# A change to a kernel

A Trainium2 kernel in raw Bass. Each change is traced through the code before it is run; then its result is given, and at the end why.

## The inputs

From the reference program:

~~~python
D_MODEL = 1024
BATCH = 1
SEQ = 256
DEPTH = 2
HEAD_DIM = 64
MLA_HEADS = D_MODEL // 2 // HEAD_DIM
MLA_NOPE = 64
MLA_ROPE = 32
MLA_QK = MLA_NOPE + MLA_ROPE
MLA_V = HEAD_DIM
Q_LORA = 3 * D_MODEL // 8
KV_LORA = D_MODEL // 4
ROPE_THETA = 10000.0
Q_BLOCK = 128
DIL_HEADS = D_MODEL // 2 // HEAD_DIM
DIL_HD = HEAD_DIM
DIL_PATTERNS = ((128, 1), (512, 4), (2048, 16))
DIL_Q_BLOCK = 64
N_BUCKETS = 32
MAX_DIST = 1024
MIX_WIDTH = MLA_HEADS * MLA_V + DIL_HEADS * DIL_HD
IN_SPLITS = (Q_LORA, KV_LORA, MLA_ROPE, DIL_HEADS * DIL_HD, DIL_HEADS * DIL_HD, DIL_HEADS * DIL_HD)
IN_WIDTH = sum(IN_SPLITS)
D_FF = 2816
CONV_W = 3
EPS = 1e-6
GRID_W = 64
CTX_LEN = 256
ATTN_W = D_MODEL // 2
N_Q_HEADS = ATTN_W // HEAD_DIM
N_KV_HEADS = max(1, N_Q_HEADS // 4)
GQA_GROUP = N_Q_HEADS // N_KV_HEADS
KV_W = N_KV_HEADS * HEAD_DIM
ROPE_AXIS_DIM = HEAD_DIM // 2
FOURIER_W = D_MODEL // 4
FOURIER_GROUPS = 4
FOURIER_GROUP_DIM = FOURIER_W // FOURIER_GROUPS
HYENA_BANDS = 16
def setup_inputs(seed=0):
    out = dict(first_inputs(seed))
    for name, value in second_inputs(seed + 1).items():
        if name != "x":
            out[name + "_2"] = value
    return out
def setup_inputs(seed=0):
    import zlib
    import numpy as np
    out = dict(_drawn_inputs(seed))
    spreads = {}
    factors = {'attn_norm': 7.655,
     'g_cq': 8.0,
     'g_ckv': 8.0,
     'g_mla_q': 8.0,
     'g_mla_k': 8.0,
     'g_dil_q': 8.0,
     'g_dil_k': 8.0,
     'conv_b': 5.238,
     'g_pre_mix_2': 3.54,
     'g_post_mix_2': 16.594,
     'g_post_ffn_2': 20.339,
     'g_q_2': 8.0,
     'g_k_2': 8.0,
     'b_hy_conv_2': 30.431,
     'hy_b1_2': 6.263,
     'hy_fr1_2': 8.0,
     'hy_b2_2': 4.174,
     'hy_fr2_2': 8.0,
     'b_ffn_conv_2': 7.129,
     'g_pre_ffn_2': 3.62}
    for name, (base, spread) in spreads.items():
        noise = np.random.default_rng([zlib.crc32(name.encode()), seed]).standard_normal(out[name].shape)
        drawn = base * np.exp(spread * noise) if base else spread * noise
        out[name] = jnp.asarray(drawn.astype(out[name].dtype))
    for name, factor in factors.items():
        out[name] = (out[name] * factor).astype(out[name].dtype)
    return out
~~~

## The kernel

This version passes the check below. Parts that the changes do not touch are left out, as marked.

~~~python
from contextlib import ExitStack
import numpy as np
import concourse.bass as bass
from concourse import mybir
F32 = mybir.dt.float32
I32 = mybir.dt.int32
FR = mybir.dt.float32r
ALU = mybir.AluOpType
ACT = mybir.ActivationFunctionType
AX_X = mybir.AxisListType.X
P = 128
SEQ, D, L = 256, 1024, 2
KD = D // P
NT = SEQ // P
HEADS, HD, MQK, ROPE = 8, 64, 96, 32
# ... lines 16 to 83 left out
    row, col = np.repeat(np.arange(4), 64), np.tile(np.arange(64), 4)
# ... lines 85 to 89 left out
def build(nc, A, out, known):
    ctx = ExitStack()
    def sb(name, shape, dt=F32):
        return ctx.enter_context(nc.sbuf_tensor(name, shape, dt))
    def sem(name):
        return ctx.enter_context(nc.semaphore(name))
    with ctx:
# ... lines 97 to 105 left out
        scr = sb("scr", [P, 9 * 512])
# ... lines 107 to 109 left out
        mx = sb("mx", [P, 16])
        den = sb("den", [P, 16])
        rden = sb("rden", [P, 16])
# ... lines 113 to 125 left out
        gq2 = sb("gq2", [P, L, 2, HD])
        cs2 = sb("cs2", [P, 2, NT, 32])
        def w_at(off, *shape):
            n = int(np.prod(shape))
            v = W[:, off:off + n]
            names = "abcde"[:len(shape)]
            return v.rearrange("p (%s) -> p %s" % (" ".join(names), " ".join(names)),
                               **{c: s for c, s in zip(names[:-1], shape[:-1])}) if len(shape) > 1 else v
# ... lines 134 to 141 left out
        stage = w_at(8192, NGRP, P)
        toep = w_at(0, HEADS, TOEP)
        rcs = w_at(3072, 2, NT, 16)
# ... lines 145 to 150 stand in the diff
        dT = w_at(14464, 8, SEQ)
        act1 = w_at(11648, NJ, SEQ)
        sqd = w_at(14464, 8, SEQ)
# ... lines 154 to 157 left out
        foud = w_at(3072, 2, P)
        KFL = [w_at(3328 + 1024 * l, 2, 2, HYW) for l in range(L)]
        gg = w_at(5376, 2, D)
# ... lines 161 to 166 stand in the diff
        sqb = w_at(T0 + 7168, 4, 10, HD)
        act2 = w_at(T0, NJ, 512)
        mixo = w_at(T0, 4, D)
        raw_h = w_at(T0 + 4096, 2, KD, P)
# ... lines 171 to 179 left out
        V_full = sem("V_full")
        V_free = sem("V_free")
        S_full = sem("S_full")
        S_free = sem("S_free")
# ... lines 184 to 188 left out
        exp_done = sem("exp_done")
# ... lines 190 to 199 left out
        ident_in = sem("ident_in")
        latent_norm = sem("latent_norm")
        mla_heads = sem("mla_heads")
# ... lines 203 to 209 stand in the diff
        rows_in = sem("rows_in")
        rows_normalised = sem("rows_normalised")
        silu_done = sem("silu_done")
# ... lines 213 to 218 left out
        vector_step = sem("vector_step")
        x_in = sem("x_in")
        SEM = {"act_split": act_split, "feat_high": feat_high, "feat_split": feat_split, "piece_high": piece_high,
               "piece_split": piece_split, "V_full": V_full, "V_free": V_free, "S_full": S_full, "S_free": S_free, "block2_in":
               block2_in, "centre_tap": centre_tap, "cond_silu": cond_silu, "dil_heads": dil_heads,
               "exp_done": exp_done, "ffn_act": ffn_act, "filter_abs": filter_abs, "filter_ready":
               filter_ready, "gain1_in": gain1_in, "gate_diag": gate_diag, "gqa_heads": gqa_heads,
# ... lines 226 to 232 stand in the diff
               "table_out": table_out, "table_spread": table_spread, "vector_step": vector_step, "x_in":
               x_in}
        FULL = {"V": V_full, "S": S_full}
        FREE = {"V": V_free, "S": S_free}
# ... lines 237 to 240 left out
        def mark(cat, *key, by=1):
            count[cat] = count.get(cat, 0) + by
            marks[(cat,) + key] = count[cat]
            if cat in ("V_free", "S_free"):
                marks[(cat,) + key] = marks[("n", cat[0]) + key] + 1
            return by
        def at(cat, *key):
            return known.get((cat,) + key, 1)
        def bank(kind, *key):
            n = known.get(("n", kind) + key, 0)
            return (PSV if kind == "V" else PSS)[:, n % 4, :]
# ... lines 252 to 256 left out
        def sc(i):
            return S2[:, (i % 2) * 512:(i % 2) * 512 + 512]
        def probs(i):
            return S2[:, 1024 + (i % 3) * 512:1536 + (i % 3) * 512]
        def pT(i):
            return S2[:, 2560 + (i % 4) * 512:3072 + (i % 4) * 512]
        def cbuf(i):
            return S2[:, (i % 8) * 512:(i % 8) * 512 + 512]
        def col(name, k, rows=P):
# ... lines 266 to 349 left out
        def slot_view(i):
            kin, n, _ = chunks[i]
# ... lines 352 to 383 left out
        diag = w_at(T0 + 9984, KD, P)
# ... lines 385 to 391 left out
        def units_block1():
            u = []
            for h in range(8):
                r = slice(64 * (h % 2), 64 * (h % 2) + 64)
# ... lines 396 to 408 stand in the diff
            for t in range(NT):
                for h in range(8):
                    g = h // 4
# ... lines 412 to 427 stand in the diff
        SQD = float(np.sqrt(D))
        FILTER_AT = {2 * (5 * l + p) + 1: (l, p) for l in range(L) for p in range(5)}
        def size(ap):
            n = 1
# ... lines 432 to 437 stand in the diff
            nth = {"V": 0, "S": 0}
            chunk_n = [0]
            piece_n = [0]
# ... lines 441 to 448 left out
            def mm(o, a, b, start=True, stop=True):
                return pe.matmul(o, a, b, start=start, stop=stop, skip_group_check=True)
# ... lines 451 to 477 left out
            def transposes(kind, key, pairs, rows=P):
                b = open_(kind, *key)
                for k, (src, cols) in enumerate(pairs):
                    ins = pe.transpose(b[0:src.shape[-1], cols], src, ident[0:rows, 0:rows])
                    if k < len(pairs) - 1:
                        settle(ins)
                ins.then_inc(FULL[kind], mark(kind + "_full", *key))
# ... lines 485 to 519 left out
            def project_split(tiles, ns, key, kinds="VS", off=0, tail=False):
                banks = [(t, kinds[t % 2], open_(kinds[t % 2], *key, t), n) for t, n in zip(tiles, ns)]
                for bank_, q, w in piece_order(banks, KD // 2, tail):
                    t, kind, b, n = bank_
                    for k in range(2):
                        c = slice(off + t * P, off + (t + 1) * P)
# ... lines 526 to 529 left out
            def tile_split(ntok, *key):
                w = piece()
                b = open_("V", *key)
                for k in range(KD):
                    ins = mm3(b[:, 0:ntok], (w[0][:, k, :], w[1][:, k, :]), (hH[:, k, 0:ntok], hL[:, k, 0:ntok]), k == 0, k == KD - 1)
                ins.then_inc(V_full, mark("V_full", *key))
# ... lines 536 to 542 stand in the diff
                        pe.wait_ge(V_free, at("V_free", ph, "qkT", 1, 2))
                        pe.wait_ge(S_free, at("S_free", ph, "qkT", 1, 3))
                    if i < n:
                        u = units[i]
                        kind = "V" if u["bias"] is not None else "S"
                        b = open_(kind, ph, "score", i)
                        for k, (q, ky, cols) in enumerate(u["scores"]):
# ... lines 550 to 570 stand in the diff
                for i in range(len(cs) + 1 if cs else 0):
                    modulation_step(l, cs, i)
            def modulation_step(l, cs, i):
# ... lines 574 to 576 left out
                if i < len(cs):
                    b = open_("V", "modrow", l, cs[i])
                    for h in range(2):
                        w = chunk()
                        for k in range(4):
                            ins = mm(b[32 * k:32 * k + 32, :], csil[:, 4 * h + k, :], w[:, k, :], h == 0, h == 1)
# ... lines 583 to 595 left out
            def hyena_filter(l, part):
                ph = ("filter", l)
                hw1, hw2, hw3 = hws[l]
                if part == 0:
                    pe.wait_ge(block2_in, at("block2_in", "all"))
                    mm(open_("V", ph, "h1")[0:64, 0:SEQ], hw1, zt).then_inc(V_full, mark("V_full", ph, "h1"))
                if part == 1:
                    pe.wait_ge(sine_done, at("sine_done", ph, 1))
                    mm(open_("V", ph, "h2")[0:64, 0:SEQ], hw2, h1[0:64, :]).then_inc(V_full, mark("V_full", ph, "h2"))
                if part == 2:
                    pe.wait_ge(sine_done, at("sine_done", ph, 2))
                    for t in range(NT):
                        mm(open_("V", ph, "h3", t), h2[0:64, t * P:(t + 1) * P], hw3).then_inc(V_full, mark("V_full", ph, "h3", t))
# ... lines 609 to 637 left out
            for l in range(L):
# ... lines 639 to 654 left out
                for base, kin, n in ((0, 3, 384), (3, 2, 512)):
                    pe.wait_ge(V_free, at("V_free", ph, "lat", base, 0))
                    pe.wait_ge(S_free, at("S_free", ph, "lat", base, 1))
# ... lines 658 to 665 left out
                if l == 0:
                    pe.wait_ge(table_spread, at("table_spread", "all"))
                    for h in range(HEADS):
                        src = bands[0][:, h, :] if h < 5 else bands[5][:, h - 5, :]
                        ins = mm(open_("VS"[h % 2], "band", h)[:, 0:TOEP], flip, src)
# ... lines 671 to 673 left out
                for t in range(NT):
                    for g in range(2):
                        transposes("VS"[g], (ph, "dT", t, g),
                                   [(dqk[:, t, 8 * g + 2 * k:8 * g + 2 * k + 2, :].rearrange("p a b -> p (a b)"),
                                     slice(k * P, k * P + P)) for k in range(4)])
                def mla_transposes(t):
                    pe.wait_ge(mla_heads, at("mla_heads", ph))
                    for g in range(4):
                        transposes("VS"[g % 2], (ph, "qkT", t, g), [(qk[:, t, 4 * g + k, :], slice(k * P, k * P + P)) for k in range(4)])
# ... lines 683 to 689 stand in the diff
                have_features(ph + ("ffn",), range(NT))
                ffn(ph, SEQ, range(NT), act1)
            for l in range(L):
# ... lines 693 to 696 left out
                def gate_rows(which):
                    for v in range(nt // 2):
                        pe.wait_ge(gate_diag, at("gate_diag", ph, which, v))
                        for h in range(2):
                            b = open_("V", ph, "gate", which, v, h)
                            for k in range(4):
                                ins = mm(b[:, k * P:(k + 1) * P], ones[:, :], diag[:, 4 * h + k, :])
# ... lines 704 to 712 left out
                for s in range(nt // 2):
# ... lines 714 to 718 left out
                    pe.wait_ge(S_free, at("S_free", ph, "fl", s, 1))
# ... lines 720 to 723 left out
                    pe.wait_ge(S_free, at("S_free", ph, "fd", s))
# ... lines 725 to 748 left out
                for t in range(4):
                    if t < nt:
                        transposes("V", (ph, "bqT", t), [(bqk[:, t, 2 * k:2 * k + 2, :].rearrange("p a b -> p (a b)"),
                                                          slice(k * P, k * P + P)) for k in range(4)])
                    transposes("S", (ph, "bkT", t), [(bqk[:, t, 8:10, :].rearrange("p a b -> p (a b)"), slice(0, P))])
# ... lines 754 to 760 stand in the diff
                to_features(ph + ("ffn",), range(nt), 1, MOD2[l]["ffn"])
                gate_rows(1)
                have_features(ph + ("ffn",), range(nt))
                ffn(ph, ntok, range(nt), act2)
                modulation(1, MOD2[l]["end"])
        def parameter_rows(eng, half):
            eng.wait_ge(ones_written, at("ones_written", "all"))
            n = 0
            for name, rows in COLS:
                dims = " ".join("abc"[:len(A[name].shape)])
                w = 64 if name in HALF else P
                src = A[name].rearrange(f"{dims} -> ({dims})").rearrange("(r n) -> r n", n=w)
                r = 0
                while r < rows:
                    g, p0 = divmod(COL[name] + r, P)
                    k = min(rows - r, P - p0)
                    for c in range(0, P, w):
                        n += 1
                        if n % 2 == half:
                            eng.dma_start(stage[p0:p0 + k, g, c:c + w], src[r:r + k, :]).then_inc(rows_in, mark("rows_in", "all", by=16))
                    r += k
        @block.sync
        def _(sp):
# ... lines 784 to 787 left out
            for i, (kin, n, parts) in enumerate(chunks):
# ... lines 789 to 795 left out
                for (ks, cs), src in parts:
                    sp.dma_start(v[:, ks, cs], src).then_inc(loaded[i % SLOTS], 16)
# ... lines 798 to 823 left out
        def _(gp):
# ... lines 825 to 871 left out
            gp.wait_ge(residual_updated, at("residual_updated", ("b2", L - 1), "ffn", 1))
            for t in range(NT):
                load(out[0, t * P:(t + 1) * P, :], xs[:, t, :], "out_stored", "all")
            gp.wait_ge(out_stored, at("out_stored", "all"))
        @block.vector
        def _(v):
            steps = [0]
            newest = [x_in, at("x_in", "all")]
            def step():
                steps[0] += 1
                mark("vector_step", steps[0])
                return 1
            def told(cat, *key):
                by = mark(cat, *key)
                newest[0], newest[1] = SEM[cat], marks[(cat,) + key]
                return by
            def wrap(x, k, r):
                v.tensor_scalar(k, x, INV2PI, MAGIC, ALU.mult, ALU.add).then_inc(vector_step, step())
                v.wait_ge(vector_step, steps[0])
                v.tensor_scalar(k, k, MAGIC, None, ALU.subtract).then_inc(vector_step, step())
                v.wait_ge(vector_step, steps[0])
                src = x
                for c in (C1, C2, C3):
                    v.scalar_tensor_tensor(r, k, -c, src, ALU.mult, ALU.add).then_inc(vector_step, step())
                    v.wait_ge(vector_step, steps[0])
                    src = r
                return v.tensor_scalar(r, r, PI_IN, -PI_IN, ALU.min, ALU.max)
            def rms(dst, sums, n, scale=None):
# ... lines 900 to 904 left out
                v.tensor_scalar(x, sums, n * EPS, None, ALU.add).then_inc(vector_step, step())
                v.wait_ge(vector_step, steps[0])
                v.tensor_scalar(t.bitcast(I32), x.bitcast(I32), 1, None, ALU.logical_shift_right).then_inc(vector_step, step())
                v.wait_ge(vector_step, steps[0])
                v.tensor_scalar(y.bitcast(I32), t.bitcast(I32), -1.0, 1597463007.0, ALU.mult, ALU.add).then_inc(vector_step, step())
                v.wait_ge(vector_step, steps[0])
                for _ in range(3):
                    v.tensor_tensor(t, y, y, ALU.mult).then_inc(vector_step, step())
                    v.wait_ge(vector_step, steps[0])
                    v.scalar_tensor_tensor(t, t, -0.5, x, ALU.mult, ALU.mult).then_inc(vector_step, step())
                    v.wait_ge(vector_step, steps[0])
                    v.scalar_tensor_tensor(y, t, 1.5, y, ALU.add, ALU.mult).then_inc(vector_step, step())
                    v.wait_ge(vector_step, steps[0])
                if scale is not None:
                    v.tensor_scalar(dst, dst, scale, None, ALU.mult).then_inc(vector_step, step())
# ... lines 920 to 929 left out
            def split_out(dst, src, cat, *key):
                k, c = dst
                v.tensor_copy(hH[:, k, c], src).then_inc(vector_step, step())
                v.wait_ge(vector_step, steps[0])
                return v.tensor_tensor(hL[:, k, c], src, hH[:, k, c].bitcast(F32), ALU.subtract).then_inc(SEM[cat], told(cat, *key))
            def to_features(ph, tiles, gain, shift=None, mod=(0, ()), before=None):
                tiles = list(tiles)
                for i in range(len(tiles) + 2):
# ... lines 938 to 949 left out
                    if 1 <= i <= len(tiles):
# ... lines 951 to 955 left out
                        for k in range(4):
                            o, src = raw_h[:, t % 2, k, :], b[:, k * P:(k + 1) * P]
                            if shift:
                                ins = v.tensor_scalar(o, src, gain(k, t), shift(k, t), ALU.mult, ALU.add)
                            else:
                                ins = v.tensor_scalar(o, src, gain(k, t), None, ALU.mult)
                        ins.then_inc(V_free, told("V_free", ph, "hT", t))
                    if i >= 2:
                        t = tiles[i - 2]
                        c = slice(t * P, (t + 1) * P)
# ... lines 966 to 969 left out
            def add_down(ph):
                def add(t):
                    if t >= NT:
                        return
                    for h in range(2):
                        v.wait_ge(FULL["VS"[t]], at("VS"[t] + "_full", ph, "down", t, h))
                        b = bank("VS"[t], ph, "down", t, h)
                        x = xs[:, t, h * 512:(h + 1) * 512]
                        v.tensor_tensor(x, x, b[:, :], ALU.add).then_inc(FREE["VS"[t]], told("VS"[t] + "_free", ph, "down", t, h))
# ... lines 979 to 1023 stand in the diff
                s = ntok // SEQ
                bv_, cv = (x.rearrange("p (s n) -> p s n", s=s) for x in (b[:, 0:ntok], c))
                if first:
                    return v.scalar_tensor_tensor(cv[:, :, 1:SEQ], bv_[:, :, 0:SEQ - 1], w0, cv[:, :, 1:SEQ], ALU.mult, ALU.add)
                return v.scalar_tensor_tensor(cv[:, :, 0:SEQ - 1], bv_[:, :, 1:SEQ], w2, cv[:, :, 0:SEQ - 1], ALU.mult, ALU.add)
# ... lines 1029 to 1031 left out
            def modulation_step(l, cs, i):
# ... lines 1033 to 1039 left out
                    v.tensor_copy(mrow[:, :], bank("V", "modrow", l, cs[i])).then_inc(V_free, told("V_free", "modrow", l, cs[i]))
                if i:
                    m = COL["b_mod_2"] + 48 * l + 4 * c
                    v.tensor_tensor(modc[:, l, :, 4 * c:4 * c + 4], bank("V", "modcol", l, c)[:, 0:8].rearrange("p (m v) -> p v m", v=2),
                                    colp[:, m:m + 4].unsqueeze(1).to_broadcast([P, 2, 4]), ALU.add).then_inc(V_free, told("V_free", "modcol", l, c))
            def hyena_filter(l, part):
                ph = ("filter", l)
                if part < 2:
# ... lines 1048 to 1050 left out
                    v.tensor_scalar(ha[0:64, :], bank("V", ph, h)[0:64, 0:SEQ], col(bn, l, 64), col(fn, l, 64),
                                    ALU.add, ALU.mult).then_inc(V_free, told("V_free", ph, h))
                    v.wait_ge(V_free, at("V_free", ph, h))
                    wrap(ha[0:64, :], hk[0:64, :], ha[0:64, :]).then_inc(sine_arg, told("sine_arg", ph, part + 1))
                if part == 2:
# ... lines 1056 to 1058 left out
                        v.tensor_tensor(hfil[:, t, :], bank("V", ph, "h3", t), decay[:, t, :], ALU.mult).then_inc(V_free, told("V_free", ph, "h3", t))
                    v.wait_ge(V_free, at("V_free", ph, "h3", 1))
                    v.tensor_tensor(hsum[:, :, :], hfil[:, :, 0:HYW], hfil[:, :, HYW:512], ALU.add).then_inc(vector_step, step())
                    v.tensor_tensor(hdif[:, :, :], hfil[:, :, 0:HYW], hfil[:, :, HYW:512], ALU.subtract).then_inc(vector_step, step())
                if part == 3:
                    v.wait_ge(V_full, at("V_full", ph, "hnorm"))
                    v.reciprocal(hrn, bank("V", ph, "hnorm")[:, 0:HYW]).then_inc(V_free, told("V_free", ph, "hnorm"))
# ... lines 1066 to 1073 left out
                        v.tensor_copy(KFL[l][:, f_, :, :], bank("V", ph, "KF", f_).rearrange("p (r c) -> p r c", r=2)).then_inc(V_free, told("V_free", ph, "KF", f_))
            def ffn_taps(ph, ntok, wname, l):
                for j in range(NJ):
# ... lines 1077 to 1079 left out
                    for g in range(2):
# ... lines 1081 to 1085 left out
                        taps(b[g], cbuf(2 * j + g)[:, 0:ntok], ntok, col(wname, l * 132 + u), None, True).then_inc(vector_step, step())
# ... lines 1087 to 1090 left out
                        taps(b[g], cbuf(2 * j + g)[:, 0:ntok], ntok, None, col(wname, l * 132 + 88 + u), False).then_inc(V_free, told("V_free", ph, "up", j, g))
            def rotate(x1, x2, tab, tmp):
# ... lines 1093 to 1095 left out
                v.tensor_tensor(tmp[3], x1, tab[3], ALU.mult).then_inc(vector_step, step())
                v.wait_ge(vector_step, steps[0])
                v.tensor_tensor(x1, tmp[0], tmp[1], ALU.subtract).then_inc(vector_step, step())
# ... lines 1099 to 1103 left out
                    v.tensor_copy(colp[:, g * P:g * P + n], bank("V", "cols", g)[:, 0:n]).then_inc(V_free, told("V_free", "cols", g))
            def table_and_angles():
                v.wait_ge(V_full, at("V_full", "table"))
                v.tensor_copy(tabrow, bank("V", "table")[0:HEADS, :]).then_inc(V_free, told("V_free", "table"))
                v.wait_ge(rope_in, at("rope_in", "all"))
                v.tensor_copy(posf[:, :], posi[:, :]).then_inc(vector_step, step())
                v.wait_ge(vector_step, steps[0])
                for t in range(NT):
                    v.tensor_scalar(sar2[:, 0, t, :], invf, posf[:, t:t + 1], None, ALU.mult).then_inc(vector_step, step())
                v.wait_ge(vector_step, steps[0])
                f = "p a b -> p (a b)"
                wrap(sar2[:, 0, :, :].rearrange(f), sar3[:, 0, :, :].rearrange(f), sarg[:, 1, :, :].rearrange(f)).then_inc(vector_step, step())
# ... lines 1116 to 1118 left out
                v.tensor_tensor(rcs[:, 0, :, :], rcs[:, 0, :, :], rcs[:, 0, :, :], ALU.mult).then_inc(vector_step, step())
                v.wait_ge(vector_step, steps[0])
                v.tensor_scalar(rcs[:, 0, :, :], rcs[:, 0, :, :], -2.0, 1.0, ALU.mult, ALU.add).then_inc(vector_step, step())
            v.wait_ge(ident_in, at("ident_in", "all"))
            v.tensor_reduce(fold[:, :], ident[:, :].rearrange("p (j v) -> p v j", j=4)[:, 0:2, :], AX_X, ALU.add).then_inc(cond_pads, mark("cond_pads", "fold"))
            v.wait_ge(x_in, at("x_in", "all"))
            for l in range(L):
# ... lines 1126 to 1134 left out
                    v.tensor_copy(o, b[:, :].rearrange("p (h d) -> p h d", h=8)).then_inc(V_free, told("V_free", ph, "in", i, 0))
                def head_scale(h_, n):
                    rms(h_, h_, n)
                    hk_ = h_.rearrange("p (t h) -> p t h", t=NT)[:, :, 8:16]
                    v.tensor_scalar(hk_, hk_, float(np.sqrt(n)), None, ALU.mult).then_inc(vector_step, step())
# ... lines 1140 to 1143 left out
                v.tensor_copy(lat[:, 0, 0:QL], b[:, 0:QL]).then_inc(V_free, told("V_free", ph, "in", 0, 0))
# ... lines 1145 to 1148 left out
                v.tensor_copy(qk[:, 0, 8:16, 64:96], b[:, KVL:KVL + ROPE].unsqueeze(1).to_broadcast([P, 8, ROPE])).then_inc(V_free, told("V_free", ph, "in", 1, 0))
                splits_to(first_piece[ph, "in", 2])
                v.wait_ge(sum_of_squares, at("sum_of_squares", ph, "lat", 3, 1))
                v.tensor_scalar(ss[:, 8:10], ss[:, 8:10], float(KVL / QL), None, ALU.mult).then_inc(vector_step, step())
# ... lines 1153 to 1168 left out
                v.tensor_reduce(hr[:, 0:32].rearrange("p (k h) -> p k h", k=8), sqd.rearrange("p k (h d) -> p k h d", h=4),
                                    AX_X, ALU.add).then_inc(vector_step, step())
# ... lines 1171 to 1176 left out
                    v.tensor_copy(qk[:, 0, 4 * c:4 * c + 4, :], b[:, 0:384].rearrange("p (h d) -> p h d", h=4)).then_inc(V_free, told("V_free", ph, "lift", 0, c, 0))
                x = dqk[:, :, :, :].rearrange("p t h d -> p (t h) d")
                v.tensor_tensor(x, x, hr[:, 0:32].unsqueeze(2).to_broadcast([P, 32, HD]), ALU.mult).then_inc(dil_heads, told("dil_heads", ph))
# ... lines 1180 to 1183 left out
                    v.tensor_copy(vh[:, 0, 4 * c:4 * c + 4, :], bh[:, :, 64:128]).then_inc(V_free, told("V_free", ph, "lift", 3, c, 0))
# ... lines 1185 to 1187 left out
                        v.tensor_copy(toep[:, h, :], bank("V", "band", h)[:, 0:TOEP]).then_inc(V_free, told("V_free", "band", h))
# ... lines 1189 to 1228 left out
                        v.tensor_tensor(x, x, b[:, :], ALU.add).then_inc(V_free, told("V_free", ph, "out", c, t))
# ... lines 1230 to 1232 left out
                    v.tensor_tensor(x, x, bank("V", ph, "out", 1, t), ALU.add).then_inc(V_free, told("V_free", ph, "out", 1, t))
# ... lines 1234 to 1237 left out
            for l in range(L):
# ... lines 1239 to 1264 left out
                            v.tensor_copy(gg[:, s, h * 512:(h + 1) * 512], b[:, :]).then_inc(V_free, told("V_free", ph, "gate", w, s, h))
# ... lines 1266 to 1271 left out
                        v.tensor_tensor(xs[:, t, :], xs[:, t, :], mixo[:, t, :], ALU.add).then_inc(residual_updated, told("residual_updated", ph, stage_, t))
# ... lines 1273 to 1290 left out
                for m in range(6):
# ... lines 1292 to 1296 left out
                    taps(b, c, ntok, col("w_hy_conv_2", 18 * l + m), None, True).then_inc(vector_step, step())
# ... lines 1298 to 1305 left out
                for t0, t1, h0, h1_ in parts:
                    n, nh = t1 - t0, h1_ - h0
                    h_ = hr[:, 0:40].rearrange("p (t h) -> p t h", t=4)[:, t0:t1, h0:h1_]
                    v.tensor_reduce(h_, sqb[:, t0:t1, h0:h1_, :], AX_X, ALU.add).then_inc(vector_step, step())
# ... lines 1310 to 1312 left out
                    v.tensor_scalar(hk_, hk_, float(np.sqrt(HD)), None, ALU.mult).then_inc(vector_step, step())
                    v.wait_ge(vector_step, steps[0])
                    x = bqk[:, t0:t1, h0:h1_, :]
                    v.tensor_tensor(x, x, h_.unsqueeze(3).to_broadcast([P, n, nh, HD]), ALU.mult).then_inc(vector_step, step())
                    v.wait_ge(vector_step, steps[0])
                    for j, hs in ((0, (0, 8)), (1, (8, 10))):
                        if hs[0] >= h0:
                            x = bqk[:, t0:t1, hs[0]:hs[1], :]
                            v.tensor_tensor(x, x, gq2[:, l, j, :].unsqueeze(1).unsqueeze(1).to_broadcast([P, n, hs[1] - hs[0], HD]), ALU.mult).then_inc(vector_step, step())
                    v.wait_ge(vector_step, steps[0])
                for t in range(NT):
# ... lines 1324 to 1329 left out
                    if t == 0:
                        ins.then_inc(vector_step, step())
# ... lines 1332 to 1336 left out
                for s in range(nt // 2):
# ... lines 1338 to 1340 left out
                    v.tensor_copy(uT.rearrange("p t c -> p (t c)"), b[:, :]).then_inc(V_free, told("V_free", ph, "uT", s))
                    for f_ in range(2):
# ... lines 1343 to 1350 left out
                        if f_ == 0:
                            ins.then_inc(vector_step, step())
# ... lines 1353 to 1362 left out
                    v.tensor_tensor(h2_, h2_, hy[:, 0:2, c], ALU.mult).then_inc(vector_step, step())
# ... lines 1364 to 1370 left out
                    v.tensor_copy(bqT[:, 0:4, t * P:(t + 1) * P], b[:, :].rearrange("p (k n) -> p k n", k=4)).then_inc(V_free, told("V_free", ph, "bqT", t))
# ... lines 1372 to 1378 left out
                            v.tensor_copy(mixo[:, t, c * 512:(c + 1) * 512], b[:, :]).then_inc(V_free, told("V_free", ph, "out", c, t))
                        if c == 1:
                            post("mix", [t])
                v.wait_ge(residual_updated, at("residual_updated", ph, "mix", nt - 1))
# ... lines 1383 to 1391 left out
                        v.tensor_copy(mixo[:, t, h * 512:(h + 1) * 512], b[:, :]).then_inc(V_free, told("V_free", ph, "down", t, h))
                    post("ffn", [t])
                v.wait_ge(residual_updated, at("residual_updated", ph, "ffn", nt - 1))
                modulation(1, MOD2[l]["end"])
        @block.scalar
        def _(ac):
# ... lines 1398 to 1417 left out
            def sumsq(x, n, c, *key):
# ... lines 1419 to 1421 left out
                ac.activation(junk[:, 0:n], x, ACT.Square, accum_out=ss[:, c:c + 1]).then_inc(sum_of_squares, mark("sum_of_squares", *key))
            def to_features(ph, tiles, gain, shift=None):
                for t in tiles:
# ... lines 1425 to 1431 left out
                    ins.then_inc(S_free, mark("S_free", ph, "hT", t))
                    ac.wait_ge(S_free, at("S_free", ph, "hT", t))
                    ac.wait_ge(V_free, at("V_free", ph, "hT", t))
                    copy(hH[:, :, t * P:(t + 1) * P], raw_h[:, t % 2, :, :]).then_inc(feat_high, mark("feat_high", ph, t))
            def attention(ph, units, heads=None):
                n = len(units)
                for i in range(n + 2):
                    if heads and i in (5, 6):
                        heads(i - 5)
                    if i < n:
# ... lines 1442 to 1456 stand in the diff
                            ins.then_inc(S_free, mark("S_free", ph, "score", i))
                    if i >= 2:
                        j = i - 2
                        if j >= 4:
                            ac.wait_ge(V_full, at("V_full", ph, "pv", (j - 4) | 1))
                        ac.wait_ge(S_full, at("S_full", ph, "pT", j))
                        b = bank("S", ph, "pT", j)
                        copy(pT(j), b[:, :]).then_inc(S_free, mark("S_free", ph, "pT", j))
            def ffn_centre(ph, ntok, wname, bname, l):
                for j in range(NJ + 1):
# ... lines 1467 to 1474 left out
                    if j < NJ:
                        for g in range(2):
# ... lines 1477 to 1482 left out
                            ac.activation(cbuf(2 * j + g)[:, 0:ntok], b[:, 0:ntok], ACT.Identity,
                                              scale=col(wname, l * 132 + 44 + u), bias=col(bname, l * 44 + u)).then_inc(centre_tap, mark("centre_tap", ph, j, g))
# ... lines 1485 to 1490 left out
            for l in range(L):
# ... lines 1492 to 1503 left out
                def input_rows(i, o):
# ... lines 1505 to 1507 left out
                    copy(o, b[:, :].rearrange("p (h d) -> p h d", h=8)).then_inc(S_free, mark("S_free", ph, "in", i, 1))
# ... lines 1509 to 1511 left out
                copy(lat[:, 1, 0:QL], b[:, 0:QL]).then_inc(S_free, mark("S_free", ph, "in", 0, 1))
# ... lines 1513 to 1516 left out
                copy(qk[:, 1, 8:16, 64:96], b[:, KVL:KVL + ROPE].unsqueeze(1).to_broadcast([P, 8, ROPE])).then_inc(S_free, mark("S_free", ph, "in", 1, 1))
# ... lines 1518 to 1522 left out
                for kin, base, nm in ((3, 0, "g_cq"), (2, 3, "g_ckv")):
# ... lines 1524 to 1527 left out
                    ins.then_inc(S_free, mark("S_free", ph, "lat", base, 1))
                input_rows(3, dqk[:, 1, 8:16, :])
                ac.wait_ge(V_free, at("V_free", ph, "in", 3, 0))
                ac.wait_ge(S_free, at("S_free", ph, "in", 3, 1))
                ac.activation(sqd, dqk[:, :, :, :].rearrange("p t h d -> p (t h d)").rearrange("p (k n) -> p k n", k=8), ACT.Square).then_inc(head_squares, mark("head_squares", ph, "dil"))
                splits_to(first_piece[ph, "in", 4], 1)
                for c in range(2):
                    ac.wait_ge(S_full, at("S_full", ph, "lift", 0, c, 1))
                    b = bank("S", ph, "lift", 0, c, 1)
                    copy(qk[:, 1, 4 * c:4 * c + 4, :], b[:, 0:384].rearrange("p (h d) -> p h d", h=4)).then_inc(S_free, mark("S_free", ph, "lift", 0, c, 1))
                for c in range(2):
# ... lines 1539 to 1541 left out
                    copy(vh[:, 1, 4 * c:4 * c + 4, :], bh[:, :, 64:128]).then_inc(S_free, mark("S_free", ph, "lift", 3, c, 1))
                if l == 0:
                    for h in range(1, HEADS, 2):
                        ac.wait_ge(S_full, at("S_full", "band", h))
                        copy(toep[:, h, :], bank("S", "band", h)[:, 0:TOEP]).then_inc(S_free, mark("S_free", "band", h))
                ac.wait_ge(V_free, at("V_free", ph, "lift", 3, 1, 0))
                ac.wait_ge(S_free, at("S_free", ph, "lift", 3, 1, 1))
                ac.activation(sq_heads, qk[:, :, :, :].rearrange("p t h d -> p (t h d)"), ACT.Square).then_inc(head_squares, mark("head_squares", ph, "mla"))
                input_rows(4, dvh[:, 1, :, :])
                for t in range(NT):
                    ac.wait_ge(S_full, at("S_full", ph, "dT", t, 1))
                    b = bank("S", ph, "dT", t, 1)
                    copy(dT[:, 4:8, t * P:(t + 1) * P], b[:, :].rearrange("p (k n) -> p k n", k=4), col("g_dil_k", l)).then_inc(S_free, mark("S_free", ph, "dT", t, 1))
                splits_to(first_piece[ph, "out", 0], 1)
                def mla_columns(t):
                    for g in (1, 3):
                        ac.wait_ge(S_full, at("S_full", ph, "qkT", t, g))
                        b = bank("S", ph, "qkT", t, g)
                        copy(qkT[0:MQK, 4 * g:4 * g + 4, t * P:(t + 1) * P], b[0:MQK, :].rearrange("p (k n) -> p k n", k=4),
                             gmc[0:MQK, l, g // 2:g // 2 + 1]).then_inc(S_free, mark("S_free", ph, "qkT", t, g))
# ... lines 1562 to 1569 left out
            for l in range(L):
# ... lines 1571 to 1575 left out
                for t in range(4):
                    if l:
                        ac.wait_ge(residual_updated, at("residual_updated", ("b2", l - 1), "ffn", t))
# ... lines 1579 to 1585 left out
                for t in range(1, nt, 2):
                    ac.wait_ge(S_full, at("S_full", ph, "q", t))
                    b = bank("S", ph, "q", t)
                    copy(bqk[:, t, 0:8, :].rearrange("p (j g) d -> p g j d", g=2),
                              b[:, :].rearrange("p (g j d) -> p g j d", g=2, d=HD)).then_inc(S_free, mark("S_free", ph, "q", t))
                splits_to(first_piece[ph, "kvf"] + 3)
                for t in range(1, 4, 2):
# ... lines 1593 to 1598 left out
                    ins.then_inc(S_free, mark("S_free", ph, "kvf", t))
                for m in range(6):
# ... lines 1601 to 1603 left out
                    ac.activation(hy[:, m, 0:ntok], b[:, 0:ntok], ACT.Identity, scale=col("w_hy_conv_2", 18 * l + 6 + m),
                                      bias=col("b_hy_conv_2", 6 * l + m)).then_inc(centre_tap, mark("centre_tap", ph, "hy", m))
                ac.wait_ge(V_free, at("V_free", ph, "kvf", 2))
                ac.wait_ge(S_free, at("S_free", ph, "kvf", 3))
# ... lines 1608 to 1652 left out
def kernel(**inputs):
# ... lines 1654 to 1659 left out
    for _ in range(2):
        nc = _bacc.Bacc("TRN2", target_bir_lowering=False, num_devices=1)
        A = {n[3:]: nc.dram_tensor(n, a.shape, mybir.dt.from_np(a.dtype), kind="ExternalInput").ap() for n, a in arrays.items()}
# ... lines 1663 to 1666 left out
~~~

## The check

Each version is built for the chip and then run in the instruction-level simulator with its race detector on. The run must end, and the outputs must be finite and agree with the reference within bounds. A version can fail by a data race, a semaphore race, a deadlock, NaN or inf, wrong values, a read of memory that it has not written, or a refusal by the build. The simulator fills memory that was never written with NaN and refuses most reads of bytes that still belong to an earlier tile.

## Change 1, to the kernel above

~~~diff
--- before.py
+++ after.py
@@ -145,6 +145,7 @@
         rtab = w_at(18432, 4, NT, 2, 16)
         qk = w_at(3200, NT, 16, MQK)
         dqk = w_at(6272, NT, 16, HD)
+        ao1 = w_at(6272, NT, 16, HD)
         vh = w_at(8320, NT, HEADS, HD)
         dvh = w_at(9344, NT, HEADS, HD)
         qkT = w_at(10368, 16, SEQ)
@@ -161,6 +162,7 @@
         T0 = 7424
         bqk = w_at(T0, 4, 10, HD)
         bv = w_at(T0 + 2560, 4, 2, HD)
+        ao2 = w_at(T0, 4, 8, HD)
         ft = w_at(T0 + 3072, 4, FOW)
         hy = w_at(T0 + 4096, 6, 512)
         bqT = w_at(T0 + 7168, 5, 512)
@@ -203,7 +205,6 @@
         modulation_ready = sem("modulation_ready")
         ones_written = sem("ones_written")
         out_stored = sem("out_stored")
-        probs_ready = sem("probs_ready")
         residual_updated = sem("residual_updated")
         rope_in = sem("rope_in")
         row_max = sem("row_max")
@@ -226,7 +227,7 @@
                "head_squares": head_squares, "hyena_out": hyena_out, "hyena_prod": hyena_prod,
                "hyena_u": hyena_u, "ident_in": ident_in, "latent_norm": latent_norm, "mla_heads":
                mla_heads, "modulation_ready": modulation_ready, "ones_written": ones_written,
-               "out_stored": out_stored, "probs_ready": probs_ready, "residual_updated":
+               "out_stored": out_stored, "residual_updated":
                residual_updated, "rope_in": rope_in, "row_max": row_max, "rows_in": rows_in,
                "rows_normalised": rows_normalised, "silu_done": silu_done, "sine_arg": sine_arg,
                "sine_done": sine_done, "sum_of_squares": sum_of_squares, "table_in": table_in,
@@ -396,13 +397,13 @@
                 u.append(dict(scores=[(dT[r, h // 2, t * P:(t + 1) * P], dT[r, 4 + h // 2, :], slice(t * SEQ, (t + 1) * SEQ))
                                       for t in range(NT)],
                               bias=[toep[:, h, P:P + SEQ], toep[:, h, 0:SEQ]], nseg=2, pair=h % 2,
-                              pv=[(dvh[:, k, h, :], t, k, k) for t in range(NT) for k in range(NT)],
-                              dst=(4 + h // 2, slice(SEQ, 512))))
+                              pv=[(dvh[:, k, h, :], t, k) for t in range(NT) for k in range(NT)],
+                              rows=(ao1, range(NT), h), dst=(4 + h // 2, SEQ)))
             for h in range(8):
                 u.append(dict(scores=[(qkT[0:MQK, h, t * P:(t + 1) * P], qkT[0:MQK, 8 + h, :], slice(t * SEQ, (t + 1) * SEQ))
                                       for t in range(NT)], bias=None, nseg=2, pair=h % 2,
-                              pv=[(vh[:, k, h, :], t, k, k) for t in range(NT) for k in range(NT)],
-                              dst=(h // 2, slice(SEQ, 512))))
+                              pv=[(vh[:, k, h, :], t, k) for t in range(NT) for k in range(NT)],
+                              rows=(ao1, range(NT), 8 + h), dst=(h // 2, SEQ)))
             return u
         def units_block2(l):
             u = []
@@ -412,16 +413,16 @@
                     r = slice(64 * g, 64 * g + 64)
                     u.append(dict(scores=[(bqT[r, h % 4, t * P:(t + 1) * P], bqT[r, 4, :], slice(0, 512))],
                                   bias=None, nseg=1, pair=h % 2,
-                                  pv=[(bv[:, k, g, :], 0, k, k) for k in range(4)],
-                                  dst=(h // 2, slice(t * P, (t + 1) * P))))
+                                  pv=[(bv[:, k, g, :], 0, k) for k in range(4)],
+                                  rows=(ao2, range(t, t + 1), h), dst=(h // 2, t * P)))
             if l == 0:
                 for h in range(8):
                     g = h // 4
                     r = slice(64 * g, 64 * g + 64)
                     u.append(dict(scores=[(bqT[r, h % 4, SEQ + t * P:SEQ + (t + 1) * P], bqT[r, 4, SEQ:512], slice(t * SEQ, (t + 1) * SEQ))
                                           for t in range(NT)], bias=None, nseg=2, pair=h % 2,
-                                  pv=[(bv[:, 2 + k, g, :], t, k, k) for t in range(NT) for k in range(NT)],
-                                  dst=(h // 2, slice(SEQ, 512))))
+                                  pv=[(bv[:, 2 + k, g, :], t, k) for t in range(NT) for k in range(NT)],
+                                  rows=(ao2, range(2, 4), h), dst=(h // 2, SEQ)))
             return u
         units1 = units_block1()
         units2 = [units_block2(l) for l in range(L)]
@@ -432,6 +433,10 @@
             for d in ap.shape[1:]:
                 n *= d
             return n
+        def out_pair(units, i):
+            n = len(units)
+            j = n - 1 if i == n + 4 else i - 6
+            return j if 0 <= j and (j < n - 1 or i == n + 4) and units[j]["pair"] == 1 else None
         block = ctx.enter_context(nc.Block())
         @block.tensor
         def _(pe):
@@ -536,7 +541,7 @@
                 owed.append(piece_used)
             def attention(ph, units, l=0, mods={}, heads=None):
                 n = len(units)
-                for i in range(n + 4):
+                for i in range(n + 5):
                     if heads and i in (5, 6):
                         heads(i - 5)
                     if heads and i == 8:
@@ -550,21 +555,30 @@
                             ins = mm(b[:, cols], q, ky)
                         ins.then_inc(FULL[kind], mark(kind + "_full", ph, "score", i))
                     if 2 <= i < n + 2:
-                        pe.wait_ge(probs_ready, at("probs_ready", ph, i - 2))
+                        if units[i - 2]["bias"] is not None:
+                            pe.wait_ge(exp_done, at("exp_done", ph, i - 2))
+                        else:
+                            pe.wait_ge(S_free, at("S_free", ph, "score", i - 2))
                         transposes("S", (ph, "pT", i - 2),
                                    [(probs(i - 2)[:, c * P:(c + 1) * P], slice(c * P, c * P + P)) for c in range(4)])
-                    if i >= 4 and units[i - 4]["pair"] == 1:
+                    if 4 <= i < n + 4 and units[i - 4]["pair"] == 1:
                         pe.wait_ge(S_free, at("S_free", ph, "pT", i - 4))
                         b = open_("V", ph, "pv", i - 4)
                         for m in (i - 5, i - 4):
                             u = units[m]
-                            r = slice(64 * u["pair"], 64 * u["pair"] + 64)
-                            two = u["nseg"] == 2
-                            nk = NT if two else 4
-                            for v, t, k, _ in u["pv"]:
-                                pcol = (2 * t + k) * P if two else k * P
-                                ins = mm(b[r, t * P:(t + 1) * P], v, pT(m)[:, pcol:pcol + P], start=(k == 0), stop=(k == nk - 1))
+                            nseg = u["nseg"]
+                            nk = NT if nseg == 2 else 4
+                            for v, t, k in u["pv"]:
+                                pcol = (nk * t + k) * P
+                                o = (nseg * u["pair"] + t) * HD
+                                ins = mm(b[:, o:o + HD], pT(m)[:, pcol:pcol + P], v, start=(k == 0), stop=(k == nk - 1))
                         ins.then_inc(V_full, mark("V_full", ph, "pv", i - 4))
+                    j = out_pair(units, i)
+                    if j is not None:
+                        pe.wait_ge(V_free, at("V_free", ph, "pv", j))
+                        rows, ts, h = units[j]["rows"]
+                        transposes("V", (ph, "outT", j), [(rows[:, t, h - 1:h + 1, :].rearrange("p h d -> p (h d)"), slice(k * P, k * P + P))
+                                                          for k, t in enumerate(ts)])
                     if i in mods:
                         modulation(l, [mods[i]])
             def modulation(l, cs):
@@ -683,7 +697,7 @@
                 pe.wait_ge(V_free, at("V_free", ph, "dT", 1, 0))
                 pe.wait_ge(S_free, at("S_free", ph, "dT", 1, 1))
                 attention(ph, units1, 0, MOD1[l]["units"], mla_transposes)
-                pe.wait_ge(V_free, at("V_free", ph, "pv", 15))
+                pe.wait_ge(V_free, at("V_free", ph, "outT", 15))
                 for c in range(2):
                     project_split(range(NT), [512] * NT, (ph, "out", c), "VV", SEQ, tail=c == 1)
                 to_features(ph + ("ffn",), range(NT), 0, MOD1[l]["ffn"])
@@ -754,7 +768,7 @@
                 pe.wait_ge(V_free, at("V_free", ph, "bqT", nt - 1))
                 pe.wait_ge(S_free, at("S_free", ph, "bkT", 3))
                 attention(ph, units2[l], 1, MOD2[l]["units"])
-                pe.wait_ge(V_free, at("V_free", ph, "pv", len(units2[l]) - 1))
+                pe.wait_ge(V_free, at("V_free", ph, "outT", len(units2[l]) - 1))
                 pe.wait_ge(hyena_out, at("hyena_out", ph, nt // 2 - 1))
                 for c in range(2):
                     project_split(range(nt), [512] * nt, (ph, "out", c), tail=c == 1)
@@ -979,45 +993,44 @@
                 return add
             def attention(ph, units, l=0, mods={}, heads=None):
                 n = len(units)
-                for i in range(n + 4):
+                for i in range(n + 5):
                     if heads and i in (5, 6):
                         heads(i - 5)
                     if i < n:
                         u = units[i]
                         g = u["nseg"]
+                        m = (2 * i) % 16
                         if u["bias"] is not None:
                             v.wait_ge(V_full, at("V_full", ph, "score", i))
                             b = bank("V", ph, "score", i)
+                            if i >= 2:
+                                v.wait_ge(exp_done, at("exp_done", ph, i - 2))
                             for t in range(2):
-                                ins = v.tensor_tensor(sc(i)[:, t * SEQ:(t + 1) * SEQ], b[:, t * SEQ:(t + 1) * SEQ], u["bias"][t], ALU.add)
+                                ins = v.tensor_tensor_reduce(sc(i)[:, t * SEQ:(t + 1) * SEQ], b[:, t * SEQ:(t + 1) * SEQ], u["bias"][t],
+                                                             -1.0, 3.0e38, ALU.add, ALU.min, mx[:, m + t:m + t + 1])
                             ins.then_inc(V_free, told("V_free", ph, "score", i))
-                            v.wait_ge(V_free, at("V_free", ph, "score", i))
-                            src = sc(i)
                         else:
                             v.wait_ge(S_full, at("S_full", ph, "score", i))
                             src = bank("S", ph, "score", i)
-                        m = (2 * i) % 16
-                        v.tensor_reduce(mx[:, m:m + g], src.rearrange("p (g k) -> p g k", g=g), AX_X, ALU.max, negate=True).then_inc(row_max, told("row_max", ph, i))
-                    if 1 <= i < n + 1:
-                        j = i - 1
-                        g = units[j]["nseg"]
-                        w = 512 // g
-                        if units[j]["bias"] is not None:
-                            v.wait_ge(exp_done, at("exp_done", ph, j))
-                        else:
-                            v.wait_ge(S_free, at("S_free", ph, "score", j))
-                        m = (2 * j) % 16
-                        v.reciprocal(rden[:, m:m + g], den[:, m:m + g]).then_inc(vector_step, step())
+                            v.tensor_reduce(mx[:, m:m + g], src.rearrange("p (g k) -> p g k", g=g), AX_X, ALU.max, negate=True).then_inc(row_max, told("row_max", ph, i))
+                    if 4 <= i < n + 4 and units[i - 4]["pair"] == 1:
+                        u = units[i - 4]
+                        g = u["nseg"]
+                        rows, ts, h = u["rows"]
+                        m = (2 * (i - 5)) % 16
+                        d, r_ = (x[:, m:m + 4].rearrange("p (u t) -> p u t", u=2)[:, :, 0:g] for x in (den, rden))
+                        v.wait_ge(V_full, at("V_full", ph, "pv", i - 4))
+                        v.reciprocal(r_, d).then_inc(vector_step, step())
                         v.wait_ge(vector_step, steps[0])
-                        for t in range(g):
-                            ins = v.tensor_scalar(probs(j)[:, t * w:(t + 1) * w], probs(j)[:, t * w:(t + 1) * w],
-                                                  rden[:, m + t:m + t + 1], None, ALU.mult)
-                        ins.then_inc(probs_ready, told("probs_ready", ph, j))
-                    if i >= 4 and units[i - 4]["pair"] == 1:
-                        u = units[i - 4]
-                        v.wait_ge(V_full, at("V_full", ph, "pv", i - 4))
-                        b = bank("V", ph, "pv", i - 4)
-                        split_out(u["dst"], b[:, 0:SEQ if u["nseg"] == 2 else P], "V_free", ph, "pv", i - 4)
+                        v.tensor_tensor(rows[:, ts.start:ts.stop, h - 1:h + 1, :].rearrange("p t u d -> p u t d"),
+                                        bank("V", ph, "pv", i - 4)[:, 0:2 * g * HD].rearrange("p (u t d) -> p u t d", u=2, t=g),
+                                        r_.unsqueeze(3).to_broadcast([P, 2, g, HD]), ALU.mult).then_inc(V_free, told("V_free", ph, "pv", i - 4))
+                    j = out_pair(units, i)
+                    if j is not None:
+                        c, t0 = units[j]["dst"]
+                        n_ = P * units[j]["nseg"]
+                        v.wait_ge(V_full, at("V_full", ph, "outT", j))
+                        split_out((c, slice(t0, t0 + n_)), bank("V", ph, "outT", j)[:, 0:n_], "V_free", ph, "outT", j)
                     if i in mods:
                         modulation(l, [mods[i]])
             def taps(b, c, ntok, w0, w2, first):
@@ -1442,15 +1455,17 @@
                         u = units[i]
                         g = u["nseg"]
                         w = 512 // g
-                        ac.wait_ge(row_max, at("row_max", ph, i))
                         src = sc(i)
-                        if u["bias"] is None:
+                        if u["bias"] is not None:
+                            ac.wait_ge(V_free, at("V_free", ph, "score", i))
+                        else:
+                            ac.wait_ge(row_max, at("row_max", ph, i))
                             ac.wait_ge(S_full, at("S_full", ph, "score", i))
                             src = bank("S", ph, "score", i)
                         m = (2 * i) % 16
                         for t in range(g):
                             ins = ac.activation(probs(i)[:, t * w:(t + 1) * w], src[:, t * w:(t + 1) * w], ACT.Exp,
-                                                bias=mx[:, m + t:m + t + 1], accum_out=den[:, m + t:m + t + 1])
+                                                scale=1.0 if u["bias"] is None else -1.0, bias=mx[:, m + t:m + t + 1], accum_out=den[:, m + t:m + t + 1])
                         if u["bias"] is not None:
                             ins.then_inc(exp_done, mark("exp_done", ph, i))
                         else:
~~~

### Trace

1. Hunks in order.
   - `ao1` aliases `dqk`, W columns 6272..8319. `ao2 = w_at(T0, 4, 8, HD)` aliases the head of `bqk`.
   - Semaphore `probs_ready` is removed from the declarations and from `SEM`.
   - Units: `pv` entries lose a field, `rows` is added, and `dst` becomes (chunk, start column).
   - `out_pair` is new, and the PE and DVE attention loops run to n+5.
   - PE: pT waits on `exp_done` or `S_free score`. pv is `mm(b[:, o:o+HD], pT, v)`. There are new `outT` transposes in V banks, and two later waits move to `outT`.
   - DVE: `tensor_tensor_reduce` gives the biased score and `mx`. Normalising moves from probs to the pv bank. An `outT` split is added.
   - ACT: waits on `V_free score` for biased units and uses scale -1.0 there.

2. Aliases. `ao1` has 2*16*64 = 2048 columns, the same as `dqk`, so it ends at 8320 where `vh` begins. `ao2` is 4*8*64 = 2048 columns and fits inside `bqk` (2560), so `bv` at T0+2560 is untouched. Could `dqk` or `bqk` still be read at the first write? That write comes at i=5, behind `v.wait_ge(V_full, at("V_full", ph, "pv", 1))`. PE issued the dT, bqT and bkT transposes before attention. The Trainium skill, TensorE page, says matmuls complete in program order, so those reads are over. `mixo` later overwrites `ao2`, but its copies wait for an "out" bank, which follows the last outT on PE. Whether a load or filter buffer placed in left-out lines uses 6272..8319 during block 1 attention is not visible.

3. `out_pair` for n=16. At i=7, j=1; at i=9, j=3; at i=19, j=13 (13 < 15). At i=20 = n+4, j=15. i=18 gives 12, which has pair 0. Is any odd unit lost or doubled? 15 could come from i-6 only at i=21, outside the loop. Each of 1,3,...,15 occurs once, and pv j is handled at j+4, before outT at j+6 (or j+5 for the last). For n=24 the last is 23 at i=28, with 21 at i=27. Closed.

4. Order of V releases. `V_free` values are "n"+1, so DVE must release in the order in which PE opens. PE at odd i does heads, score i, pv i-4, outT i-6, mods. DVE does heads, score i, pv i-4, outT i-6, mods. At i=20 both do only outT 15 and possible mods. The orders match. On S: PE does score i then pT i-2, as ACT does.

5. Slots and deadlock. In the biased stretch the V sequence from trip 3 to trip 7 is s3, s4, qkT, qkT, s5, pv 1, modrow, modcol, qkT, qkT, s6, s7, pv 3, oT 1. s(i) is freed by DVE at trip i. That release needs `exp_done(i-2)`, which ACT gives at its trip i-2 after copying pT(i-5), filled by PE at trip i-3. Opening pv 3 needs the first qkT of trip 6. Opening s6 and s7 needs modrow and modcol of trip 5. outT(i-6) waits for `V_free pv(i-6)`, from DVE trip i-2. Heads at i=6 open two V banks: four back from the first (modcol, modrow, pv 1, s5) is s5, released by DVE at trip 5, which needs `exp_done(3)`. No wait points forward.

6. Biased scores. `tensor_tensor_reduce(..., -1.0, 3.0e38, ALU.add, ALU.min, mx)` reads as out = -(s+bias) with the running minimum from 3e38, so mx = -max. ACT computes exp(-1 * out + mx) = exp(s+bias-max). That is correct if the arguments mean scale, then initial value; the definition is not printed and the Trainium skill does not say. Only one input is in PSUM, as the PSUM page requires. The write of `sc(i)` over `sc(i-2)` is held by `v.wait_ge(exp_done, at("exp_done", ph, i - 2))`. The first half's accumulator has no increment of its own; the second instruction's follows it on the strict FIFO Vector queue.

7. `mx` reuse, since DVE's per-trip wait on exp has gone. Slot (2i)%16 repeats after 8 units. At i=8 exp(0) must be over: DVE had waited `exp_done(5)` at i=7. At i=14 exp(6) must be over: at i=13 DVE waited for pv 9, which PE issues after ACT's pT(9) copy, hence after exp(9). In block 2 at i=8, pv 3 at i=7 covers exp(0). Closed.

8. `den`. At i=5, m=0 and the view of 4 columns is units 0 and 1, `t` inside. At i=11, m=12 and the view ends at 16. Were those accumulators written? pv(i-4) follows `S_free pT(i-4)`, which ACT raises after exp of both units. Overwrite by exp(j+8) needs DVE's trip j+8, after the reciprocal of trip j+4 or j+5. For nseg=1 the view takes [.., 0:1], the only column ACT wrote.

9. `probs` has three slots. ACT's exp(i) overwrites probs(i-3), and in trip i-1 ACT waited `S_full pT(i-3)`. The transpose of probs(i) now waits for `exp_done` or `S_free score`, both put on the last Exp. `pT` reuse keeps its wait on pv((j-4)|1), and PE still reads pT only in pv.

10. pv arithmetic. `pcol = (nk*t+k)*P`: for nseg=2 it gives 0,128,256,384; for nseg=1, k*128. lhsT = pT chunk [keys, queries], rhs = v [keys, 64], so out is [queries, 64]. `o` is 0,64 for pair 0 and 128,192 for pair 1, or 0 and 64 for nseg=1. Start flags clear bits for the whole bank; does that break a group? Each (unit, t) group ends before the next starts, so nothing open is lost.

11. Normalising. Bank columns `(u t d)`, `r_` [P,2,g] broadcast to HD, and output `p u t d` have the same order, with three free dims each. The reciprocal is waited for before use. Dividing after the PV sum equals dividing the probabilities. Softmax numerators are at most 1, so nothing overflows.

12. outT. `rows[:, t, h-1:h+1, :]` is 128 contiguous columns; its transpose puts head h-1 on partitions 0..63 and h on 64..127, as the old `r` did. For the second half of block 1, `rows` h = 8+h gives rows 8..15 with `dst` chunk h//2. PE waits for `V_free pv j`. `split_out` reads 256 or 128 columns and writes hH and hL at `t0`, then releases the bank. The out projection waits for `V_free outT` of the last unit.

13. Weighing. No ordering fault, slot cycle or index error was found. The riskiest new access is the write into `ao1`/`ao2` over `dqk`/`bqk`, closed by the `V_full pv` wait behind the earlier transposes. What remains is the meaning and legality of `tensor_tensor_reduce` and unseen tenants of `ao1`'s columns. The forecast is that the version passes.

Verdict before the run: it passes the check (chance of passing: 77 in 100).

### Result

The version passed the check.

## Why change 1 passed

A near version failed with a data race:

~~~text
RaceCondition: Single-core race (core 0)
WRITE(scr) without proper synchronization with prior op READ(scr) which is Activation instruction #85, but this WRITE is only synchronized with Activation instructions through #84.
Prior Instruction I-16134 : ACT Activation wait:S[V_free]>=23 out=[dt.float32@scr_set+1024:[[4608, 128], [1, 256]], dt.float32@den_set:[[16, 128], [1, 1]]] in=[dt.float32@scr_set:[[4608, 128], [1, 256]], dt.float32@mx_set:[[16, 128], [1, 1]], -1, 0] func=ActivationFunctionType.Exp 
[cut]
~~~

From that version to this one:

~~~diff
--- before.py
+++ after.py
@@ -1004,4 +1004,6 @@
                             v.wait_ge(V_full, at("V_full", ph, "score", i))
                             b = bank("V", ph, "score", i)
+                            if i >= 2:
+                                v.wait_ge(exp_done, at("exp_done", ph, i - 2))
                             for t in range(2):
                                 ins = v.tensor_tensor_reduce(sc(i)[:, t * SEQ:(t + 1) * SEQ], b[:, t * SEQ:(t + 1) * SEQ], u["bias"][t],
~~~

The easiest place to break is the two-slot score buffer, `sc(i)` at `(i % 2) * 512`. In the old kernel, in trip i, the Vector engine waited for `exp_done` of unit i-1 where that unit had a bias, to normalise `probs(j)`. The wait of trip i-1 also ensured that the Exp of unit i-2 had finished reading before `sc(i)` was written. The change removes that block. The same protection now comes from `v.wait_ge(exp_done, at("exp_done", ph, i - 2))`, placed before `tensor_tensor_reduce`.

The near version differs only in lacking that guard. Its message names a WRITE(scr) against Activation #85, a READ(scr). That read starts at scr offset 0 with `den` offset 0, output at scr+1024 and scale -1. Offset 0 is an even unit's slot, `den` column 0 means i is a multiple of 8, and scr+1024 means i is a multiple of 3, so this is the first half of unit 0's Exp. The writer is not printed; it is likely unit 2's score. The write was synchronised only through #84.

The rule comes from the code's slot arithmetic and the message: slot reuse across engines needs a wait that covers the last reader (on it or on something that follows it), and `V_full` of the new score does not supply one.

On a chip. No chip run of this version is shown, and a pass in the simulator leaves that open.

The trace in hindsight. The forecast was right. Step 6 decided it: it named the write of `sc(i)` over `sc(i-2)` and the `exp_done` wait that holds it, which is exactly what the near version lacks. Step 6 guessed the meaning of `tensor_tensor_reduce`; the pass settles that for the simulator. Step 2 left open who else uses the `ao1` columns, and step 5 assumed the left-out `heads` body; the pass closes both for the checker. On step 13, the most exposed access proved to be `sc(i)`, which step 6 had closed, while the alias write it ranked first also held.

To carry over. When a change deletes a consumer block that waited every trip, list the other buffers that its wait protected, such as a two-slot scratch, and find the new wait on the last reader before each reuse.
